# ScalarE waits on `s_lora` instead of `s_y` before it rewrites `y_bd` for every group after the first

A Trainium2 kernel in Tile, reviewed for correctness before it was run.

## The reference

~~~python
import numpy as np
def setup_inputs():
    batch, seq, d_model, r = 16, 512, 768, 16
    return {
        "x": np.random.randn(batch, seq, d_model).astype(np.float32),
        "A": np.random.randn(d_model, r).astype(np.float32) * 0.1,
        "B": np.random.randn(r, d_model).astype(np.float32) * 0.1,
        "scale": 0.5,
    }
def reference(x: np.ndarray, A: np.ndarray, B: np.ndarray, scale: float) -> np.ndarray:
    lora = np.matmul(np.matmul(x, A), B)
    return (x + scale * lora).astype(np.float32)
import numpy as _np_drawn
_drawn = setup_inputs
def setup_inputs():
    _np_drawn.random.seed(5108608)
    return _drawn()
~~~

## The kernel before

This version failed with a data race:

~~~text
RaceCondition: Single-core race (core 0)
WRITE(y_bd) without proper synchronization with prior op READ(y_bd) which is PE instruction #60, but this WRITE is only synchronized with PE instructions through #58.
Prior Instruction I-369 :  PE Matmult out=[dt.float32@lora_ps0_set+512:[[1536, 128], [1, 256]]] in=[dt.float16@b_mm_set+512:[[768, 128], [1, 256]], dt.float16@y_bd_set+512:[[1024, 128], [1, 128]]] start_tensor_calc=True stop_tensor_calc=True tile_size=(128, 128) tile_position=(0, 0)  update:S[s_free0]-=1
Current Instruction I-163 : ACT Activation wait:S[s_y]>=2 out=[dt.float16@y_bd_set:[[1024, 32], [128, 8], [1, 32]]] in=[dt.float32@ps_yt_set:[[256, 32], [1, 256]], 0, 0.5, 0] func=ActivationFunctionType.Identity  update:S[s_narrow]++1
Prior Instruction Traceback:
Current Instruction Traceback:
~~~

~~~python
from contextlib import ExitStack
import concourse.bass as bass
import concourse.tile as tile
from concourse import bass_utils, mybir
from concourse.bass import ds, ts
from concourse._compat import with_exitstack
MM_DT = mybir.dt.float16
PARTS = [8, 8, 16, 16, 16]
GROUP = 8
SUB = 4
APART = 4
SETS, SET = 3, 4
@with_exitstack
def tile_lora_fused_kernel(
    ctx: ExitStack,
    tc: tile.TileContext,
    x: bass.AP,
    A: bass.AP,
    B: bass.AP,
    scale: bass.AP,
    out: bass.AP,
):
    nc = tc.nc
    fp32 = mybir.dt.float32
    P = 128
    Q = 32
    NQ = P // Q
    x2 = x.flatten_outer_dims()
    out2 = out.flatten_outer_dims()
    T, D = x2.shape
    R = A.shape[1]
    NC = D // 64
    NG = sum(PARTS) // GROUP
    PAIRS = GROUP // 2
    assert sum(PARTS) * P == T and NG * GROUP == sum(PARTS)
    sc = float(scale)
    def sb(name, shape, dtype):
        return nc.alloc_sbuf_tensor(name, shape, dtype).ap()
    def ps(name, shape):
        return nc.alloc_psum_tensor(name, shape, fp32).ap()
    ROOM = sum(PARTS[:-1])
    x_all = sb("x_sb", [P, ROOM, D], fp32)
    a_rows = sb("a_rows", [P, 64 * R], fp32)
    a_t = sb("a_t", [P, 2, R, Q], fp32)
    w_one = sb("w_one", [Q, NC, 2, R], MM_DT)
    b_rows = sb("b_rows", [P, D], fp32)
    b_half = sb("b_half", [P, D], MM_DT)
    pick = sb("pick", [P, NQ, Q], MM_DT)
    w_bd = sb("w_bd", [P, NC, 2, P], MM_DT)
    b_mm = sb("b_mm", [P, D], MM_DT)
    xn = sb("xn", [P, GROUP, D], MM_DT)
    xt = sb("xt", [P, GROUP, D], MM_DT)
    y_bd = sb("y_bd", [P, GROUP, P], MM_DT)
    moved = sb("moved", [P, 2, 2, D], fp32)
    lora = [ps(f"lora_ps{i}", [P, 2, D]) for i in range(2)]
    y_ps = ps("ps_yt", [P, GROUP, Q])
    sems = []
    def sem(name):
        sems.append(nc.alloc_semaphore(name))
        return sems[-1]
    parts = []
    where = []
    tok = 0
    for i, S in enumerate(PARTS):
        parts.append(tok)
        where += [(i, s) for s in range(S)]
        tok += S * P
    def memory(t2, i, s, n):
        S = PARTS[i]
        return t2[ds(parts[i], S * P), :].rearrange("(p s) d -> p s d", s=S)[:, ds(s, n), :]
    def held(i, s, n):
        return tiles(where.index((i, s)), n)
    def tiles(t, n):
        return x_all[:, ds(t % ROOM, n), :]
    LOADS = [
        (0, 0, 2), (0, 2, 6), (1, 0, 8), (2, 0, 8), (2, 8, 8), (3, 0, 16), (4, 0, 8), (4, 8, 8)
    ]
    s_load = [sem(f"s_load{k}") for k in range(len(LOADS))]
    def load_of(t):
        i, s = where[t]
        return next(k for k, ld in enumerate(LOADS) if ld[0] == i and ld[1] <= s < ld[1] + ld[2])
    assert SETS * SET == NC
    s_a, s_b = sem("s_a"), sem("s_b")
    s_ready, s_brows, s_pick = sem("s_ready"), sem("s_brows"), sem("s_pick")
    s_w, s_bh, s_bp, s_bm = sem("s_w"), sem("s_bh"), sem("s_bp"), sem("s_bm")
    s_first, s_narrow, s_turned, s_taken = sem("s_first"), sem("s_narrow"), sem("s_turned"), sem("s_taken")
    s_y, s_spread, s_lora = sem("s_y"), sem("s_spread"), sem("s_lora")
    s_free = [sem(f"s_free{p}") for p in range(PAIRS)]
    s_out0, s_out1, s_raise = sem("s_out0"), sem("s_out1"), sem("s_raise")
    s_sum, s_out = tc.alloc_semaphore("s_sum"), tc.alloc_semaphore("s_out")
    MMS = 2 * NC
    STORES = [(0, 0, 8), (1, 0, 8), (2, 0, 16), (3, 0, 16), (4, 0, 16)]
    STORED = [where.index((i, s + n - 1)) // GROUP for i, s, n in STORES]
    section = ExitStack()
    section.enter_context(tc.tile_critical(sync_engine=mybir.EngineType.Pool, no_gpsimd_drain=True))
    def on_sync(e):
        def load(k):
            ld = LOADS[k]
            e.dma_start(out=held(*ld), in_=memory(x2, *ld)).then_inc(s_load[k], 16)
        def summed(k):
            e.wait_ge(s_sum, k + 1)
        def store(k, done):
            st = STORES[k]
            e.dma_start(out=memory(out2, *st), in_=held(*st)).then_inc(done, 16)
        load(0)
        load(1)
        e.wait_ge(s_ready, 1)
        blocks = A.rearrange("(c e) r -> c (e r)", e=64)
        for c in range(SETS):
            e.dma_start(
                out=a_rows[c : SET * SET : SET, :], in_=blocks[ds(c * SET, SET), :]
            ).then_inc(s_a, 16)
        e.wait_ge(s_brows, 1)
        e.dma_start(out=b_rows[0 : R * APART : APART, :], in_=B).then_inc(s_b, 16)
        for k in range(2, len(LOADS) - 2):
            load(k)
        for p in range(2, PAIRS):
            e.sem_inc(s_free[p], 1)
        summed(0)
        summed(1)
        e.wait_ge(s_lora, 2 * PAIRS + 2)
        store(0, s_out0)
        store(1, s_out1)
        e.wait_ge(s_out0, 16)
        load(len(LOADS) - 2)
        e.wait_ge(s_out1, 16)
        load(len(LOADS) - 1)
        for k in range(2, len(STORES) - 1):
            summed(k)
            e.wait_ge(s_raise, STORED[k] + 2)
            if k == 2:
                e.wait_ge(s_narrow, 3 * 6)
            store(k, s_out)
    here = set()
    def narrowed(e, copy, g, first, n=SUB):
        t = g * GROUP + first
        for k in dict.fromkeys(load_of(t + k) for k in range(n)):
            if (e, k) not in here:
                here.add((e, k))
                e.wait_ge(s_load[k], 16)
        if g:
            e.wait_ge(s_taken, g)
        ins = copy(out=xn[:, ds(first, n), :], in_=tiles(t, n))
        ins.then_inc(s_narrow if g else s_first if first else s_a, 1)
    LAST = PAIRS - 1
    def added(e, g):
        xs = tiles(g * GROUP + 2 * LAST, 2)
        e.wait_ge(s_lora, (g + 1) * PAIRS + 2)
        ins = e.tensor_tensor(out=xs, in0=xs, in1=moved[:, g % 2], op=mybir.AluOpType.add)
        if g in STORED:
            ins.then_inc(s_sum, 1)
    def on_gpsimd(e):
        e.memset(a_rows[0:Q], 0.0).then_inc(s_ready, 1)
        e.memset(b_rows, 0.0).then_inc(s_brows, 1)
        e.memset(pick, 0.0).then_inc(s_pick, 1)
        e.memset(w_bd.rearrange("p c k m -> p (c k m)").bitcast(fp32), 0.0)
        e.memset(y_bd.rearrange("p s m -> p (s m)").bitcast(fp32), 0.0).then_inc(s_ready, 1)
        e.wait_ge(s_pick, 1)
        e.affine_select(
            out=pick, in_=pick, compare_op=mybir.AluOpType.not_equal, fill=1.0, base=0,
            pattern=[[0, NQ], [-APART, Q]], channel_multiplier=1,
        ).then_inc(s_pick, 1)
        narrowed(e, e.tensor_copy, 0, 0, SUB // 2)
        e.wait_ge(s_pick, 2)
        e.wait_ge(s_b, 16)
        e.tensor_copy(out=b_half, in_=b_rows).then_inc(s_bh, 1)
        e.wait_ge(s_ready, 3)
        e.tensor_copy(
            out=w_one.rearrange("i (c e) k r -> i c e (k r)", c=SETS),
            in_=a_t[0:Q].rearrange("i k r (e c) -> i c e (k r)", c=SET)[:, 0:SETS, 0:SET, :],
        ).then_inc(s_w, 1)
        e.wait_ge(s_w, 1)
        for b in range(NQ):
            e.tensor_copy(
                out=w_bd[ds(b * Q, Q), :, :, ds(b * Q, R)], in_=w_one
            ).then_inc(s_w, 1)
            e.wait_ge(s_w, b + 2)
        for g in range(1, NG):
            narrowed(e, e.tensor_copy, g, SUB)
            if g > 1:
                added(e, g - 2)
        added(e, NG - 2)
    def on_scalar(e):
        narrowed(e, e.copy, 0, SUB // 2, SUB // 2)
        narrowed(e, e.copy, 0, SUB)
        e.wait_ge(s_bp, 1)
        e.copy(out=b_mm, in_=lora[0][:, 0, :]).then_inc(s_bm, 1)
        for g in range(NG):
            if g + 1 < NG:
                narrowed(e, e.copy, g + 1, 0)
            e.wait_ge(s_y, g + 1)
            for b in range(NQ):
                q = ds(b * Q, Q)
                last = e.mul(out=y_bd[q, :, q], in_=y_ps[q, :, :], mul=sc)
                if b == 0 and g + 1 < NG:
                    last.then_inc(s_narrow, 1)
            last.then_inc(s_spread, 1)
            if g:
                e.wait_ge(s_lora, g * PAIRS)
                e.copy(out=moved[:, (g - 1) % 2], in_=lora[LAST % 2]).then_inc(s_free[LAST], 1)
    def on_vector(e):
        e.wait_ge(s_a, SETS * 16 + 1)
        e.transpose(
            out=a_t[0:Q].rearrange("i k r c -> i (k r) c"),
            in_=a_rows[0:Q].rearrange("c (i k r) -> c (k r) i", k=2, r=R),
        ).then_inc(s_ready, 1)
        def turned(first, n):
            ts = [v[:, ds(first, n), :].bitcast(fp32) for v in (xt, xn)]
            return e.transpose(out=ts[0], in_=ts[1])
        def summed(g, p):
            xs = tiles(g * GROUP + 2 * p, 2)
            e.wait_ge(s_lora, g * PAIRS + p + 1)
            ins = e.tensor_tensor(out=xs, in0=xs, in1=lora[p % 2], op=mybir.AluOpType.add)
            if p == LAST:
                ins.then_inc(s_sum, 1)
            elif g + 1 < NG or p + 2 < PAIRS:
                ins.then_inc(s_free[p], 1)
        for h in range(2):
            e.wait_ge(s_first, h + 1)
            ins = turned(h * SUB, SUB)
        ins.then_inc(s_turned, 1)
        for g in range(NG):
            if g + 1 < NG:
                e.wait_ge(s_narrow, 3 * (g + 1))
                turned(0, GROUP).then_inc(s_turned, 1)
            for p in range(PAIRS if g + 1 == NG else LAST):
                summed(g, p)
    def on_tensor(e):
        xv = xt.rearrange("p s (c j k) -> p s c j k", c=NC, k=2)
        def projected(first, last):
            for m in range(first, last):
                c, k = divmod(m, 2)
                mm = e.matmul(
                    y_ps, w_bd[:, c, k, :], xv[:, :, c, :, k],
                    start=(m == 0), stop=(m == MMS - 1),
                )
                if m == 0:
                    mm.then_inc(s_turned, -1)
                if m == 1:
                    mm.then_inc(s_taken, 1)
                if m == MMS - 1:
                    mm.then_inc(s_y, 1)
        def raised(p):
            if p == 0:
                e.wait_ge(s_spread, 1)
            free = s_free[(p + 2) % PAIRS]
            e.wait_ge(free, 1)
            t = lora[p % 2]
            mms = []
            for k in range(2):
                for n0, w in ((0, 512), (512, 256)) if k == 0 else ((0, 256), (256, 512)):
                    mms.append(e.matmul(
                        t[:, k, ds(n0, w)], y_bd[:, 2 * p + k, :], b_mm[:, ds(n0, w)],
                        start=True, stop=True,
                    ))
            if p == 0:
                mms[0].then_inc(s_raise, 1)
                mms[2].then_inc(s_spread, -1)
            mms[1].then_inc(free, -1)
            mms[-1].then_inc(s_lora, 1)
        e.wait_ge(s_pick, 2)
        e.wait_ge(s_bh, 1)
        for n0, w in ((0, 512), (512, 256)):
            last = e.matmul(
                lora[0][:, 0, ds(n0, w)], pick.rearrange("p b r -> p (b r)"),
                b_half[:, ds(n0, w)], start=True, stop=True,
            )
        last.then_inc(s_bp, 1)
        e.wait_ge(s_w, 1 + NQ)
        e.wait_ge(s_turned, 1)
        projected(0, MMS)
        e.wait_ge(s_bm, 1)
        with e.Fori(0, NG - 1):
            raised(0)
            raised(1)
            e.wait_ge(s_turned, 1)
            projected(0, MMS)
            raised(2)
            raised(3)
        for p in range(PAIRS):
            raised(p)
    on_sync(nc.sync)
    on_gpsimd(nc.gpsimd)
    on_scalar(nc.scalar)
    on_vector(nc.vector)
    on_tensor(nc.tensor)
    nums = [s.num for s in sems]
    assert nums == list(range(nums[0], nums[0] + len(nums)))
    nc.gpsimd.wait_ge(s_sum, len(STORED))
    nc.gpsimd.sem_clear(range(nums[0], nums[-1] + 1))
    section.close()
    with tc.tile_critical(sync_engine=mybir.EngineType.PE, no_gpsimd_drain=True) as so_far:
        nc.tensor.wait_ge(s_out, (len(STORES) - 3) * 16)
    last = nc.sync.dma_start(out=memory(out2, *STORES[-1]), in_=held(*STORES[-1]))
    tc.add_manual_dep(
        last.ins, so_far.name,
        mybir.DependencyInfo(mybir.DependencyClass.NoSync, mybir.DependencyReason.SCHED_ONLY),
    )
_INS = ['x', 'A', 'B', 'scale']
_OUTS = [((16, 512, 768), 'float32')]
_NUMBERS = {'scale': 0.5}
def kernel(**inputs):
    import numpy as _np
    import concourse.bacc as _bacc
    import concourse.tile as _tile
    from concourse import mybir as _mybir
    from concourse.bass_utils import run_bass_kernel_spmd as _run
    nc = _bacc.Bacc("TRN2", target_bir_lowering=False, num_devices=1)
    arrays, args = {}, []
    for name in _INS:
        if name in _NUMBERS:
            args.append(_NUMBERS[name])
            continue
        a = _np.ascontiguousarray(inputs[name])
        if a.dtype.kind in "iu":
            a = a.astype(_np.int64)
        arrays[f"in_{name}_dram"] = a
        args.append(nc.dram_tensor(f"in_{name}_dram", a.shape, _mybir.dt.from_np(a.dtype), kind="ExternalInput").ap())
    for i, (shape, dtype) in enumerate(_OUTS):
        dt = _mybir.dt.from_np(_np.dtype(dtype))
        args.append(nc.dram_tensor(f"out_{i}_dram", shape, dt, kind="ExternalOutput").ap())
    with _tile.TileContext(nc) as tc:
        tile_lora_fused_kernel(tc, *args)
    r = _run(nc, [arrays], core_ids=[0])
    got = tuple(r.results[0][f"out_{i}_dram"] for i in range(len(_OUTS)))
    return got[0]
~~~

## The change

The kernel computes `x + scale * (x A) B` over eight groups of eight 128-token tiles. TensorE runs the next group's projection between the second and third output pair of the current group. The change makes ScalarE wait until all four pairs of the previous group are raised (`s_lora >= g * PAIRS`) before it overwrites the single `y_bd` buffer. Because TensorE works in program order, that one wait also covers the new projection in `y_ps` and the `lora[1]` result copied into `moved`, so the later wait is dropped.

~~~diff
--- before.py
+++ after.py
@@ -187,17 +187,19 @@
         e.copy(out=b_mm, in_=lora[0][:, 0, :]).then_inc(s_bm, 1)
         for g in range(NG):
             if g + 1 < NG:
                 narrowed(e, e.copy, g + 1, 0)
-            e.wait_ge(s_y, g + 1)
+            if g:
+                e.wait_ge(s_lora, g * PAIRS)
+            else:
+                e.wait_ge(s_y, 1)
             for b in range(NQ):
                 q = ds(b * Q, Q)
                 last = e.mul(out=y_bd[q, :, q], in_=y_ps[q, :, :], mul=sc)
                 if b == 0 and g + 1 < NG:
                     last.then_inc(s_narrow, 1)
             last.then_inc(s_spread, 1)
             if g:
-                e.wait_ge(s_lora, g * PAIRS)
                 e.copy(out=moved[:, (g - 1) % 2], in_=lora[LAST % 2]).then_inc(s_free[LAST], 1)
     def on_vector(e):
         e.wait_ge(s_a, SETS * 16 + 1)
         e.transpose(
~~~

## The check

The check is the build for the chip, then a run in the instruction-level simulator with its race detector on. The run must end, and the outputs must be finite and agree with the reference within bounds. The ways it can end:

A. it passes
B. a data race: two accesses to the same memory (SBUF, PSUM or DRAM) that nothing orders
C. a semaphore race: a wait that different increments can meet, or an increment or clear that is not ordered with a wait and can change what the wait sees
D. deadlock or hang: instructions wait on each other for ever, whether the build finds the cycle, the simulator stops, or the run times out
E. NaN or inf turns up in an output or on the way
F. wrong values: finite, but they differ from the reference by more than the check allows
G. a read of memory that was never written or still holds another tile's data, or an access out of bounds
H. the build refuses the kernel: no space, an operand or instruction that the hardware rules do not allow, or a check of the builder such as low-precision accumulation
I. the chip stops the program with an error

## The review, before the run

**y_bd, the reported race.** TensorE runs `raised(0)`, `raised(1)`, `projected`, `raised(2)`, `raised(3)` per trip. The old `s_y >= 2` covered 2+24+8+24 = 58 matmuls, and `raised(2)` is #59 onward. The new wait for group g is met by `mms[-1].then_inc(s_lora, 1)` of `raised(3)` of group g-1, the last reader of `y_bd`. For g = 0, `s_y >= 1` suffices: the `y_bd` memset precedes the `s_w` increments that TensorE waits for.

**y_ps.** `projected(g)` precedes `raised(2)` and `raised(3)` of g-1 on TensorE, so `s_lora >= 4g` also means that `y_ps` is complete. `projected(g+1)` overwrites it only after `raised(0)` of g waited for `s_spread`, which the last `mul` raises.

**Deadlock from the later wait.** `raised(2)` and `raised(3)` of g-1 need `s_free[0]` and `s_free[1]`, from VectorE's `summed(g-1, 0)` and `summed(g-1, 1)`. Those follow `turned` for group g, which needs `mul(g-1)`, not `mul(g)`. `raised(0)` of g needs `s_spread` and `s_free[2]`; `raised(1)` needs `s_free[3]` from the ScalarE copy in trip g. `narrowed(g+1)` needs `s_taken >= g+1`, raised by `projected(g)`, also earlier. No cycle.

**xt, xn.** VectorE rewrites `xt` after `s_narrow >= 3*(g+1)`, which includes `mul(g)` and hence the end of `projected(g)`. `xn` is rewritten after `s_taken`, raised after TensorE waited for `s_turned`. No increment of the next group can enter a `s_narrow` wait early, because both `narrowed(g+2)` calls need `projected(g+1)`.

**lora and moved.** Each `raised(p)` waits for the pair two steps back. Copy g-1 into `moved[(g-1) % 2]` follows `added(g-3)`: `s_lora >= 4g` implies `projected(g)`, `turned` and GpSimd's `narrowed(g)`, issued after `added(g-3)`. `added(g)` waits for `(g+1)*4+2`, so `raised(1)` of g+1 has already consumed `s_free[3]` from that copy.

**Up/down semaphores.** Decrements of `s_turned`, `s_spread` and `s_free` all precede the next increment through `s_lora` or `s_y`. `s_free[2]` and `s_free[3]` start at 1 from SyncE. In the last group only pairs 0 and 1 raise theirs, exactly what `raised(2)` and `raised(3)` consume. `s_y` now has one wait; its other seven increments precede the clear through `s_lora` and `s_sum`.

**Stores and x slots.** `STORED` is [0, 1, 3, 5, 7]: four `s_sum` increments from GpSimd and one from VectorE make 5. VectorE's three pairs reach a store through `s_free[2]`, `raised(0)` of the next group, `s_lora` and `added`. Loads 6 and 7 reuse slots 0–15 only after `s_out0` and `s_out1`.

**Space, layout, numerics.** SBUF is about 203 KiB per partition. Each `lora` takes three PSUM banks and `y_ps` part of a seventh; no matmul crosses a bank. The Trainium skill's PSUM page says a start clears accumulation bits over a whole bank; here only `y_ps` accumulates, alone in its bank. The paired 32×32 transposes match `w_bd`, whose unused columns are zeroed, and `pick` replicates B with zero rows above 16. fp16 operands give small errors on values near 1.

**Least trust: the tail.** VectorE's last `s_sum` increment is not formally ordered after `added(5)`, and SyncE waits for 4. With these engine speeds GpSimd's add comes well before the final group ends. Also, `sem_clear` covers `s_raise` and `s_narrow`, while SyncE's wait `s_raise >= 7` has no formal edge to the clear. SyncE should pass it long before the fifth `s_sum`. A strict semaphore check could object. The change touches neither place, and the earlier run stopped before reaching them.

A 68%, B 11%, C 11%, D 4%, E 1%, F 3%, G 1%, H 1%, I 0%.

Forecast: A

## The result

The version failed with a semaphore race.

~~~text
SemaphoreRace: DVE (I-287) increments semaphore 131:s_sum from 4 to 5 and is not ordered after SP (I-85)'s wait for it >= 4, which can be met by Pool (I-143) (incremented it to 4) and also by this update: on hardware the wait may pass after either.
~~~

## The repair

A later version passed the same check. Against the failing version:

~~~diff
--- before.py
+++ after.py
@@ -87,6 +87,7 @@
     s_y, s_spread, s_lora = sem("s_y"), sem("s_spread"), sem("s_lora")
     s_free = [sem(f"s_free{p}") for p in range(PAIRS)]
     s_out0, s_out1, s_raise = sem("s_out0"), sem("s_out1"), sem("s_raise")
+    s_end = sem("s_end")
     s_sum, s_out = tc.alloc_semaphore("s_sum"), tc.alloc_semaphore("s_out")
     MMS = 2 * NC
     STORES = [(0, 0, 8), (1, 0, 8), (2, 0, 16), (3, 0, 16), (4, 0, 16)]
@@ -131,6 +132,7 @@
             if k == 2:
                 e.wait_ge(s_narrow, 3 * 6)
             store(k, s_out)
+        e.sem_inc(s_end, 1)
     here = set()
     def narrowed(e, copy, g, first, n=SUB):
         t = g * GROUP + first
@@ -147,7 +149,7 @@
         xs = tiles(g * GROUP + 2 * LAST, 2)
         e.wait_ge(s_lora, (g + 1) * PAIRS + 2)
         ins = e.tensor_tensor(out=xs, in0=xs, in1=moved[:, g % 2], op=mybir.AluOpType.add)
-        if g in STORED:
+        if g in STORED or g + 2 == NG:
             ins.then_inc(s_sum, 1)
     def on_gpsimd(e):
         e.memset(a_rows[0:Q], 0.0).then_inc(s_ready, 1)
@@ -214,7 +216,7 @@
             e.wait_ge(s_lora, g * PAIRS + p + 1)
             ins = e.tensor_tensor(out=xs, in0=xs, in1=lora[p % 2], op=mybir.AluOpType.add)
             if p == LAST:
-                ins.then_inc(s_sum, 1)
+                ins.then_inc(s_end, 1)
             elif g + 1 < NG or p + 2 < PAIRS:
                 ins.then_inc(s_free[p], 1)
         for h in range(2):
@@ -289,6 +291,7 @@
     nums = [s.num for s in sems]
     assert nums == list(range(nums[0], nums[0] + len(nums)))
     nc.gpsimd.wait_ge(s_sum, len(STORED))
+    nc.gpsimd.wait_ge(s_end, 2)
     nc.gpsimd.sem_clear(range(nums[0], nums[-1] + 1))
     section.close()
     with tc.tile_critical(sync_engine=mybir.EngineType.PE, no_gpsimd_drain=True) as so_far:
~~~

## Which parts matter

Each of these was run through the same check:

- only the part of the repair at lines 90 to 90 (from `s_sum, s_out = tc.alloc_semaphore("s_sum"), tc.alloc_semaphore("s_out"`) of the failing version: failed with a semaphore race, as before
- only the part of the repair at lines 150 to 150 (from `if g in STORED:`) of the failing version: failed with a semaphore race, as before
- the repair without its part at lines 134 to 134 (from `here = set()`) of the failing version: deadlocked ("DeadlockException: Deadlock detected! / simulate(): machine quiescent with 5 timeline(s) still parked — deadlock: /   core 0 I-395: parked on SemWait { wait: SyncWait { sync_type: semaphore, id: 131, ant_name: Some("s_end"), wait_mode: sem_ge_imm, wait_value: Some(2), wait_reg: None }, receive_overhead_ns: 8 }")
- the repair without its part at lines 150 to 150 (from `if g in STORED:`) of the failing version: deadlocked ("DeadlockException: Deadlock detected! / simulate(): machine quiescent with 5 timeline(s) still parked — deadlock: /   core 0 I-395: parked on SemWait { wait: SyncWait { sync_type: semaphore, id: 132, ant_name: Some("s_sum"), wait_mode: sem_ge_imm, wait_value: Some(5), wait_reg: None }, receive_overhead_ns: 8 }")
- the repair without its part at lines 217 to 217 (from `ins.then_inc(s_sum, 1)`) of the failing version: failed with a semaphore race, as before
- the repair without its part at lines 292 to 292 (from `nc.gpsimd.sem_clear(range(nums[0], nums[-1] + 1))`) of the failing version: failed with a semaphore race ("SemaphoreRace: Pool (I-395) clears semaphore 118:s_narrow from 21 to 0 and is not ordered after SP (I-83)'s wait for it >= 18, which this update can make false again: on hardware the wait may pass before that, after it, or never.")

## Why

**The counts.** `STORED` is [0, 1, 3, 5, 7]. GpSimd calls `added(0)` to `added(5)` in its loop and `added(6)` after it. With `if g in STORED:`, only `added(0)`, `added(1)`, `added(3)` and `added(5)` increment `s_sum`, which makes four.

The fifth comes from another engine. In `summed(7, 3)` on VectorE, `if p == LAST:` runs `ins.then_inc(s_sum, 1)`. SyncE's `e.wait_ge(s_sum, k + 1)` asks for 4 at k = 3, and that wait is meant to stand for `added(5)`.

**Why the two increments are unordered.** VectorE's last add waits for `s_lora` >= 32, so it follows TensorE's last pair. The last GpSimd work that this chain needs is `narrowed(7)`, through `s_narrow` >= 21. In program order `added(5)` comes after `narrowed(7)`. After that point no engine on the way to VectorE's increment waits for GpSimd again.

`added(3)` does come before `narrowed(7)`, so the count is at least 3 when VectorE increments. If `added(5)` is late, VectorE takes `s_sum` from 3 to 4 and SyncE's wait passes. `store(3)` may then send part 3 (tiles 32 to 47) before `added(5)` has updated tiles 46 and 47.

In the simulated run Pool was in time, and the tool saw VectorE go "from 4 to 5". It still objected, because nothing orders that update after SP's wait, "which can be met by Pool (I-143) (incremented it to 4) and also by this update".

**The change under review has no part in this.** It moves a ScalarE wait to protect `y_bd`. The earlier run stopped at that race, before the tail of `s_sum` was judged. The repair keeps the changed wait and passes.

**What cures it.** VectorE's last increment moves to `ins.then_inc(s_end, 1)`. Without that part the run failed as before. `s_sum` then has one incrementing engine, so a count of 4 can only mean that `added(5)` is done.

`if g in STORED or g + 2 == NG:` lets `added(6)` supply the fifth count. Alone it left the race as before. Without it, GpSimd parked on `s_sum` >= 5, so the move requires it; it also makes that wait cover the end of `added(6)`. This is a cure: the wait can no longer be met by the wrong event.

**A second fault behind the first.** `sem_clear` resets semaphores that SyncE may still be waiting on, and GpSimd's waits before it do not cover SyncE. With the repair minus `nc.gpsimd.wait_ge(s_end, 2)`, the check failed on clearing `s_narrow` "from 21 to 0" without order after SP's wait for >= 18.

The repaired SyncE program ends with `e.sem_inc(s_end, 1)`, and GpSimd waits for 2: one from SyncE, one from VectorE. Dropping SyncE's increment left GpSimd parked on `s_end` >= 2. Declaring `s_end` alone changed nothing.

**Not settled.** No run shows the wait passing too early or wrong output. In the failing version the same edge from SyncE to the clear is missing, but the run stopped before the clear was judged. An explicit order between `added(5)` and VectorE's increment, in place of a second semaphore, is not run.

## On a chip

It could do harm: if GpSimd fell far enough behind, SyncE could store tiles 46 and 47 before `added(5)` had finished adding their LoRA term. This rests on the code, on the tool's "on hardware the wait may pass after either", and on the Trainium skill's page "Trainium Architecture — The Big Picture", which says that engines run in parallel and synchronize only through semaphores. No chip run is shown, and how likely GpSimd is to lag that far is not shown either.

## The review in hindsight

The review found the exact spot: "VectorE's last `s_sum` increment is not formally ordered after `added(5)`, and SyncE waits for 4." It then set this aside with "With these engine speeds GpSimd's add comes well before the final group ends", forecast A, and gave C 11%.

Speed was the wrong test. The check runs a race detector, and letter C asks whether different increments can meet one wait. The review's own sentence already answered that.

Counting "four `s_sum` increments from GpSimd and one from VectorE make 5" checked the total only. Asking which four of the five can make `s_sum` >= 4 true gives two answers, the second being `added(0)`, `added(1)`, `added(3)` and VectorE.

"The change touches neither place, and the earlier run stopped before reaching them" was true, and a reason to keep the doubt: a run that stopped earlier vouches for nothing after its stop.

The concern about `sem_clear` was also right: the run without the wait on `s_end` failed on `s_narrow`, one of the two semaphores it named. The closing of the `y_bd` race held, since the repaired version keeps that wait and passes.

## What to carry to other kernels

When two engines increment one semaphore, list for each wait which sets of increments can reach its value; a correct total is not enough. If a later increment from another engine can replace the one the wait stands for, give that engine its own semaphore or order its increment after the one the wait stands for (the second way was not run here), then list the sets again, and do not close the doubt with expected speeds. Before a bulk semaphore clear, check that every engine with a wait on a cleared semaphore has signalled that it is past it. After a fix for a first reported race, review the rest of the program as if unchecked, because that run ended before judging it.
